# A change to a kernel

A Trainium2 kernel in Tile for eight cores. Each change is traced through the code before it is run; then its result is given, and at the end why.

## The inputs

From the reference program:

~~~python
D_MODEL = 1024
BATCH = 1
SEQ = 1024
DEPTH = 1
N_MLSTM_HEADS = 4
MLSTM_WIDTH = D_MODEL // 2
V_HEAD_DIM = MLSTM_WIDTH // N_MLSTM_HEADS
QK_HEAD_DIM = V_HEAD_DIM // 2
QK_WIDTH = N_MLSTM_HEADS * QK_HEAD_DIM
N_GATES = 4 * N_MLSTM_HEADS
CHUNK = 128
N_FOURIER_GROUPS = 4
FOURIER_WIDTH = D_MODEL - MLSTM_WIDTH
FOURIER_GROUP_DIM = FOURIER_WIDTH // N_FOURIER_GROUPS
MIX_WIDTH = MLSTM_WIDTH + FOURIER_WIDTH
IN_SPLITS = [QK_WIDTH, QK_WIDTH, MLSTM_WIDTH, MLSTM_WIDTH, FOURIER_WIDTH, N_GATES]
IN_COLS = sum(IN_SPLITS)
D_FF = 4 * D_MODEL
N_MOD = 6
ALPHA = (2 * DEPTH) ** 0.25
BETA = (8 * DEPTH) ** -0.25
LN_EPS = 1e-5
kernel_name = "hybrid_mlstm_fnet_deepnorm_adaln_block"
_first_inputs = setup_float32
_narrow_inputs = setup_float32
~~~

The reference program's inputs, by name, type and shape, before any split over the cores:

~~~text
x: bfloat16 [1, 1024, 1024]
c: bfloat16 [1, 1024]
w_ada: bfloat16 [1, 1024, 6144]
b_ada: bfloat16 [1, 6144]
w_in: bfloat16 [1, 1024, 2064]
b_gate: bfloat16 [1, 16]
mlstm_norm_w: bfloat16 [1, 512]
w_out: bfloat16 [1, 1024, 1024]
ln1_g: bfloat16 [1, 1024]
ln1_b: bfloat16 [1, 1024]
w_ff1: bfloat16 [1, 1024, 4096]
b_ff1: bfloat16 [1, 4096]
w_ff2: bfloat16 [1, 4096, 1024]
b_ff2: bfloat16 [1, 1024]
ln2_g: bfloat16 [1, 1024]
ln2_b: bfloat16 [1, 1024]
~~~

## The kernel

This version passes the check below. Parts that the changes do not touch are left out, as marked.

~~~python
import numpy as np
import ml_dtypes
import concourse.bass as bass
import concourse.tile as tile
from concourse import mybir
from concourse.libnrt import PhysicalAddress, get_dma_mask_from_physical, logical_to_physical_core_id
from concourse.kernels.custom_comms.operand import DstId, remote_transfer
F32 = mybir.dt.float32
BF = mybir.dt.bfloat16
ALU = mybir.AluOpType
ACT = mybir.ActivationFunctionType
AX = mybir.AxisListType
ALPHA = 2 ** 0.25
EPS = 1e-5
GROUP = [list(range(8))]
SHARE = {"fo": "P", "fq": "Sw", "rr": "wps", "x1p": "wp", "yy": "wp", "rx": "ln1_t", "h2": "xn", "x1": "qS"}
# ... lines 17 to 39 left out
def _send(cc, arm, dst_phys, src, dst, sem):
    pa = PhysicalAddress.from_phys(dst_phys)
    mask = get_dma_mask_from_physical(arm.pa.phys, dst_phys)
    cc.remote_dma_fused([remote_transfer(
# ... lines 44 to 46 left out
def _swap(tc, cc, src, dst, sem):
    n = 0
    for arm in tc.SwitchCoreId([mybir.EngineType.Pool], n=128):
        n = _send(cc, arm, _peer(arm.pa.phys), src, dst, sem)
    trig = cc.last_trigger
    cc.wait_inc(sem, n, acquire=[dst])
    return trig
def _join(tc, cc, pairs, sem):
    n = 0
    for arm in tc.SwitchCoreId([mybir.EngineType.Pool], n=256):
        h = arm.logical % 2
        n = 0
        for src, dst in pairs:
            for phys in (_peer(arm.pa.phys), arm.pa.phys):
                n += _send(cc, arm, phys, src, dst(h), sem)
    cc.wait_inc(sem, n, acquire=[dst(h) for _, dst in pairs for h in (0, 1)])
def kernel(tc, ins, outs):
    nc = tc.nc
    V, S, G, T = nc.vector, nc.scalar, nc.gpsimd, nc.tensor
# ... lines 66 to 70 left out
    pid = nc.sync.partition_id()
    head = pid // 2
# ... lines 73 to 86 left out
    d_t = nc.inline_tensor(np.ascontiguousarray(tt.reshape(128, -1)).astype(bf), name="c_t")
    d_cd = nc.inline_tensor(np.ascontiguousarray(cdt.reshape(64, -1)).astype(bf), name="c_cd")
    d_id = nc.inline_tensor(np.concatenate([np.eye(128), tri, tri.T, sel, neg16], 1).astype(bf), name="c_id")
    def after(later, earlier):
        tc.add_manual_dep(later.ins, earlier.ins.name, mybir.DependencyInfo(
            mybir.DependencyClass.Sync, mybir.DependencyReason.DATA), reason="order")
    with tc.tile_pool(name="sb", bufs=1) as sb, \
            tc.tile_pool(name="ps", bufs=8, space=bass.MemoryType.PSUM) as pp, \
            tc.manual_schedule(engines={mybir.EngineType.PE, mybir.EngineType.DVE, mybir.EngineType.Activation}):
        def bank(shape=(128, 512), dt=F32):
            return pp.tile(list(shape), dt, name="bank", tag="b")
        def st(shape, dt, name):
            return sb.tile(list(shape), dt, name=name, tag=SHARE.get(name, name))
# ... lines 100 to 105 left out
        w1t = st([128, 8, 2048], BF, "w1t")
        w2t = st([128, 16, 1024], BF, "w2t")
        rows = {}
        for nm, n in (("mlstm_norm_w", 512), ("ln1_g", 1024), ("ln1_b", 1024), ("ln2_g", 512), ("ln2_b", 512), ("b_ff2", 1024)):
            rows[nm] = st([128, n], BF, "r_" + nm)
        b1r = st([16, 128], BF, "b1r")
        hmo = st([128, 8, 128], BF, "hmo")
        hr = st([128, 8, 64], BF, "hr")
        abr = st([64, 8, 256], BF, "abr")
        modA = st([128, 8, 2], F32, "modA")
        modB = st([128, 8, 4], F32, "modB")
        epst = st([128, 1], F32, "epst")
        V.memset(epst[:], EPS)
# ... lines 119 to 128 left out
        badaB = st([1, 512], BF, "badaB")
        bg16 = st([128, 16], BF, "bg16")
        nc.gpsimd.dma_start(out=badaA[:], in_=b_ada[:, bass.ds(pidg * 256, 256)])
        wadaA = w2t[:, 4:6, :].rearrange("p a (b c) -> p (a b) c", c=256)
        wadaB = w2t[:, 0:4, :].rearrange("p a (b c) -> p (a b) c", c=512)
        wsrc = w_ada.rearrange("(p k) n -> p k n", k=8)
        nc.sync.dma_start(out=wadaA[:], in_=wsrc[:, :, bass.ds(pid * 256, 256)])
# ... lines 136 to 141 left out
        nc.sync.dma_start(out=wp[:, :, 0:64], in_=win_k[:, :, bass.ds(pid * 64 + 512, 64)])
        nc.sync.dma_start(out=wp[:, :, 64:128], in_=win_k[:, :, bass.ds(pid * 64 + 1536, 64)])
        nc.sync.dma_start(out=wp[:, :, 128:192], in_=win_k[:, :, bass.ds(head * 64, 64)])
        nc.sync.dma_start(out=wp[:, :, 192:256], in_=win_k[:, :, bass.ds(head * 64 + 256, 64)])
        nc.sync.dma_start(out=badaB[:], in_=b_ada[:, bass.ds(pid * 512 + 2048, 512)])
        dft = w2t[:, 12:16, :].rearrange("p a (b c) -> p a b c", c=512)
# ... lines 148 to 158 left out
        G.memset(Mx[:], 0.0)
# ... lines 160 to 163 left out
        G.memset(selE[:], 0.0)
        G.tensor_copy(out=selE[0:64, :, 0:64], in_=idt[0:64, 384:392].unsqueeze(2).broadcast_to([64, 8, 64]))
        G.tensor_copy(out=selE[64:128, :, 64:128], in_=idt[64:128, 392:400].unsqueeze(2).broadcast_to([64, 8, 64]))
        def warm(n):
            wb = bank()
            for _ in range(n):
                T.matmul(wb[:], lhsT=wz[:, 0:128], rhs=wz[:], start=True, stop=True)
        def ln_stats(src, name):
# ... lines 172 to 174 left out
            V.bn_stats(out=stt[:, 0], in_=src[:, 0:512])
            V.bn_stats(out=stt[:, 1], in_=src[:, 512:1024])
            V.bn_aggr(out=mv[:], in_=stt[:])
            S.activation(out=rs[:], in_=mv[:, 1:2], func=ACT.Ln, bias=epst[:])
            S.activation(out=rs[:], in_=rs[:], func=ACT.Exp, scale=-0.5)
            return mv, rs
        ce = st([128, 8], F32, "ce")
        S.activation(out=ce[:], in_=cvec[:], func=ACT.Exp, scale=-1.0)
        mv, rs = ln_stats(xs, "lnx")
        V.tensor_scalar(out=ce[:], in0=ce[:], scalar1=1.0, scalar2=None, op0=ALU.add)
        V.reciprocal(out=ce[:], in_=ce[:])
        cact = st([128, 8], BF, "cact")
        V.tensor_tensor(out=cact[:], in0=ce[:], in1=cvec[:], op=ALU.mult)
        xn = st([128, 1024], BF, "xn")
        V.tensor_scalar(out=xn[:], in0=xs[:], scalar1=mv[:, 0:1], scalar2=rs[:], op0=ALU.subtract, op1=ALU.mult)
        def gemv(w, b, n, pm, ms):
            for m in ms:
                for k in range(8):
                    T.matmul(pm[:, m:m + 1], lhsT=w[:, k, m * 128:(m + 1) * 128], rhs=cact[:, k:k + 1], start=(k == 0), stop=False)
                T.matmul(pm[:, m:m + 1], lhsT=b[0:1, m * 128:(m + 1) * 128], rhs=one1[:, 0:1], start=False, stop=True)
# ... lines 195 to 197 left out
        V.tensor_copy(out=cf[:, 0:3], in_=idt[:, 0:384].rearrange("p (a b) -> p a b", a=3))
        bigm = st([128, 2, 128], BF, "bigm")
        V.tensor_scalar(out=bigm[:], in0=cf[:, 1:3], scalar1=-30000.0, scalar2=30000.0, op0=ALU.mult, op1=ALU.add)
        for hf in range(2):
            pt = bank((128, 4, 128), BF)
# ... lines 203 to 205 left out
            if hf == 0:
                S.copy(out=hown[:, 0:4], in_=pt[:])
            else:
                V.tensor_copy(out=hown[:, 4:8], in_=pt[:])
        pm1 = bank((128, 2))
        gemv(wadaA, badaA, 2, pm1, (0, 1))
        modm = st([128, 2], F32, "modm")
        V.tensor_copy(out=modm[:], in_=pm1[:])
        V.memset(cf[:, 3], 1.0)
        V.tensor_copy(out=cf[:, 4], in_=idt[:, 127::-1])
        idf, triF, triB, ones, flip = [cf[:, i, :] for i in range(5)]
        negm = st([64, 16], F32, "negm")
        V.tensor_copy(out=negm[:], in_=idt[0:64, 400:416])
        selM = st([128, 2, 8], F32, "selM")
        G.tensor_copy(out=selM[:, 0], in_=selE[:, :, 0])
        G.tensor_copy(out=selM[:, 1], in_=selE[:, :, 64])
        def mask(d):
            Mb = bank((128, 4, 128))
            T.matmul(Mb[:], lhsT=idb, rhs=bigm[:, d, :].unsqueeze(1).broadcast_to([128, 4, 128]), start=True, stop=False, skip_group_check=True)
# ... lines 225 to 227 left out
        hall = [w1t[:, i, :].rearrange("p (b c) -> p b c", c=256) for i in range(4)]
# ... lines 229 to 234 left out
        with tc.collective(replica_groups=GROUP, shared_outs=[h_[:] for h_ in hall] + [modA[:], gall[:]], sems=6) as cc:
            def send_h(i):
                return cc.remote_dma_broadcast_einops(hall[i][:], hown[:, 2 * i:2 * i + 2].rearrange("p k s -> p (k s)"), remote_sem=cc.sems[2 + i], repeat="R p f -> S p R f")
            i0 = cc.remote_dma_broadcast_einops(modA[:], modm[:], remote_sem=cc.sems[0], repeat="R p f -> S p R f")
            ih = [send_h(0), send_h(1)]
            cc.wait_inc(cc.sems[0], i0, acquire=[modA[:]])
            mA = modA[:].rearrange("p r m -> p (r m)")
            V.tensor_scalar(out=sc1[:], in0=mA[:, 8:16], scalar1=1.0, scalar2=None, op0=ALU.add)
            w16s = st([128, 8, 16], BF, "w16s")
            V.tensor_tensor(out=w16s[:], in0=w16[:], in1=sc1[:].unsqueeze(2).broadcast_to([128, 8, 16]), op=ALU.mult)
            V.tensor_copy(out=shb[:], in_=mA[:, 0:8])
            pg = bank((128, 16))
# ... lines 247 to 250 left out
            pb = bank((128, 128))
# ... lines 252 to 254 left out
            S.copy(out=browB[:], in_=pb[:, 0:64])
            pq = bank((128, 1))
# ... lines 257 to 259 left out
            S.copy(out=bqk[:, 0:1], in_=pq[:, 0:1])
            S.mul(out=bqk[0:64, 1:2], in_=pq[0:64, 0:1], mul=0.125)
            scale_wp(0)
            scale_wp(1)
            V.tensor_tensor(out=gown[:], in0=pg[:], in1=bg16[:], op=ALU.add)
            for k in range(2, 8):
                scale_wp(k)
            i3 = cc.remote_dma_broadcast_einops(gall[:], gown[:], remote_sem=cc.sems[1], repeat="R p f -> S p R f")
            trig_g = cc.last_trigger
            ih += [send_h(2), send_h(3)]
            for i in range(4):
# ... lines 271 to 277 stand in the diff
        vz = [bank((128, 4, 128)), bank((128, 4, 128))]
        qk = bank()
        def proj(k, what="qv"):
            hv = hall[k // 2][:].rearrange("p r (k s) -> p r k s", k=2)
            if "q" in what:
                T.matmul(qk[:], lhsT=wps[:, k, 128:256], rhs=hv[:, bass.ds(halfp * 4, 4), k % 2, :], start=(k == 0), stop=(k == 7))
            if "v" in what:
                for b in range(8):
                    T.matmul(vz[b // 4][:, b % 4, :], lhsT=hv[:, b, k % 2, :], rhs=wps[:, k, 0:128], start=(k == 0 and b % 4 == 0), stop=(k == 7), skip_group_check=True)
# ... lines 287 to 289 left out
        V.tensor_copy(out=gates[:].rearrange("p d g (c o) -> p c (d g) o", o=1),
                      in_=gall[:].rearrange("p c (g h) -> p c g h", h=4)[:, :, :, bass.ds(headv, 1)])
# ... lines 292 to 294 left out
        V.scalar_tensor_tensor(out=af[:], in0=fgate, scalar=-1.0, in1=fgate, op0=ALU.mult, op1=ALU.max)
        S.activation(out=af[:], in_=af[:], func=ACT.Exp, scale=-1.0)
        S.activation(out=af[:], in_=af[:], func=ACT.Ln, bias=1.0)
        lf = st([128, 2, 8], F32, "lf")
        V.scalar_tensor_tensor(out=lf[:], in0=fgate, scalar=0.0, in1=af[:], op0=ALU.min, op1=ALU.subtract)
        onesv = cf[:, 3, 0:7]
        V.tensor_tensor_scan(out=px[:, 0, 1:8], data0=onesv, data1=lf[:, 0, 0:7], initial=0.0, op0=ALU.mult, op1=ALU.add)
        V.tensor_tensor_scan(out=px[:, 1, 6::-1], data0=onesv, data1=lf[:, 1, 7:0:-1], initial=0.0, op0=ALU.mult, op1=ALU.add)
        Fp = bank((128, 2, 8))
        T.matmul(Fp[:], lhsT=ones, rhs=px[:], start=True, stop=False, skip_group_check=True)
        for d, tr in ((0, triF), (1, triB)):
            T.matmul(Fp[:, d, :], lhsT=tr, rhs=lf[:, d, :], start=False, stop=(d == 1), skip_group_check=True)
        proj(2)
        Fs = st([128, 2, 8], F32, "Fs")
        V.tensor_copy(out=Fs[:], in_=Fp[:])
        a4 = a2[:, 0:144].rearrange("p (d x) -> p d x", x=72)[:, :, 0:64].rearrange("p d (b e) -> p d b e", e=32)[:, :, :, 0:8]
        V.tensor_tensor(out=a4, in0=igate.unsqueeze(2).broadcast_to([128, 2, 2, 8]), in1=Fs[:].unsqueeze(2).broadcast_to([128, 2, 2, 8]), op=ALU.subtract)
        At = bank((64, 128))
# ... lines 313 to 319 left out
        S.activation(out=ko[:], in_=qk[64:128, :], func=ACT.Identity, bias=bqk[64:128, 0:1])
        S.activation(out=qo[:], in_=qk[0:64, :], func=ACT.Identity, bias=bqk[0:64, 1:2], scale=0.125)
        Ml = st([64, 128], F32, "Ml")
        V.tensor_tensor_scan(out=Ml[:], data0=At[:], data1=zer[:], initial=0.0, op0=ALU.max, op1=ALU.max)
        dg = st([16, 16], F32, "dg")
        V.tensor_scalar(out=dg[:], in0=idf[0:16, 0:16], scalar1=Ml[0:16, 127:128], scalar2=None, op0=ALU.mult)
        Xp = bank((64, 16))
        T.matmul(Xp[:], lhsT=ones[0:16, 0:64], rhs=dg[:], start=True, stop=True)
        V.tensor_tensor(out=xm[:, 0:16], in0=Xp[:], in1=negm[:], op=ALU.add)
        pmx = st([64, 1], F32, "pmx")
        V.tensor_reduce(out=pmx[:], in_=xm[:], axis=AX.X, op=ALU.max)
        dgp = st([16, 16], F32, "dgp")
        V.tensor_scalar(out=dgp[:], in0=idf[0:16, 0:16], scalar1=pmx[0:16], scalar2=None, op0=ALU.mult)
        Md = st([64, 128], F32, "Md")
        DD = st([128, 128], BF, "DD")
        V.tensor_scalar(out=Md[:], in0=Ml[:], scalar1=pmx[:], scalar2=pmx[:], op0=ALU.max, op1=ALU.subtract)
        V.tensor_copy(out=DD[0:64], in_=Md[:])
        V.tensor_tensor(out=DD[32:64], in0=Md[32:64], in1=DD[32:64], op=ALU.subtract)
        V.tensor_copy(out=DD[64:128], in_=DD[0:64, ::-1])
        proj(3, "v")
        proj(4, "v")
        pmb = bank((128, 16))
        T.matmul(pmb[:], lhsT=ones[0:16, :], rhs=dgp[:], start=True, stop=True)
        exb = st([128, 2, 8], F32, "exb")
        V.tensor_tensor(out=exb[:], in0=a4[:, :, 0, :], in1=pmb[:].rearrange("p (d c) -> p d c", d=2), op=ALU.subtract)
        proj(5, "v")
        qT = st([128, 1024], BF, "qT")
        kT = st([64, 1024], BF, "kT")
        with tc.collective(replica_groups=GROUP, shared_outs=[qT[:], kT[:]], sems=1, alternate_barrier_sems=True) as cc:
            _join(tc, cc, [(ko[:], lambda h: kT[:, 512 * h:512 * h + 512]),
                                  (qo[:], lambda h: qT[0:64, 512 * h:512 * h + 512]),
                                  (qo[:], lambda h: qT[64:128, 512 * h:512 * h + 512])], cc.sems[0])
        S.copy(out=Atc[:], in_=At[:])
        nA = st([64, 128], F32, "nA")
        LA = st([128, 128], BF, "LA")
# ... lines 355 to 361 stand in the diff
            after(d_, qev)
        V.tensor_scalar(out=Mx[0:32], in0=Ml[0:32], scalar1=pmx[0:32], scalar2=None, op0=ALU.max)
        dg2 = st([16, 2, 16], F32, "dg2")
        V.tensor_scalar(out=dg2[:, 0], in0=idf[0:16, 0:16], scalar1=Mx[0:16, 127:128], scalar2=None, op0=ALU.mult)
        V.tensor_scalar(out=dg2[:, 1], in0=idf[0:16, 0:16], scalar1=Md[0:16, 127:128], scalar2=-1.0, op0=ALU.mult, op1=ALU.mult)
        V.tensor_copy(out=Mx[64:96], in_=Mx[0:32, ::-1])
        P = st([128, 2, 8, 128], BF, "P")
        eS = st([128, 1024], BF, "eS")
        qS = st([128, 1024], BF, "qS")
        def build_P(hf, d, full=False):
            Mb = masks.pop((hf, d)) if (hf, d) in masks else mask(d)
            if full:
                T.matmul(Mb[:], lhsT=LA[:], rhs=selE[:, 4 * hf:4 * hf + 4, 64 * d:64 * d + 1].broadcast_to([128, 4, 128]), start=False, stop=False, skip_group_check=True)
            for q in range(4):
                T.matmul(Mb[:, q, :], lhsT=selE[:, 4 * hf + q, 64 * d:64 * d + 1].broadcast_to([128, 128]), rhs=DD[:], start=False, stop=(q == 3), skip_group_check=True)
            if full:
                S.activation(out=P[:, d, 4 * hf:4 * hf + 4], in_=Mb[:], func=ACT.Exp, scale=-1.0)
            else:
                for q in range(4):
                    S.activation(out=P[:, d, 4 * hf + q], in_=Mb[:, q], func=ACT.Exp, scale=-1.0, bias=exb[:, d, 4 * hf + q:4 * hf + q + 1])
        def build_eS(hf):
            eb = bank((128, 4, 128))
            for q in range(4):
                T.matmul(eb[:, q, :], lhsT=selE[:, 4 * hf + q, :], rhs=DD[:], start=True, stop=True)
            S.activation(out=eS[:, 512 * hf:512 * hf + 512], in_=eb[:].rearrange("p a b -> p (a b)"), func=ACT.Exp, scale=-1.0)
        proj(6, "v")
        build_P(0, 0)
        V.tensor_tensor(out=LA[32:64], in0=nA[32:64], in1=LA[32:64], op=ALU.subtract)
        V.tensor_copy(out=LA[64:128], in_=LA[0:64, ::-1])
        xp = bank((128, 3, 16))
# ... lines 392 to 395 left out
        V.tensor_tensor(out=ex[:, 0].rearrange("p (d c) -> p d c", d=2), in0=a4[:, :, 0, :], in1=xp[:, 0, :].rearrange("p (d c) -> p d c", d=2), op=ALU.subtract)
        V.tensor_copy(out=ex[:, 1], in_=xp[:, 1])
        V.scalar_tensor_tensor(out=ex[:, 2], in0=Fs[:].rearrange("p d c -> p (d c)"), scalar=-1.0, in1=xp[:, 2], op0=ALU.mult, op1=ALU.subtract)
        S.activation(out=ex[:], in_=ex[:], func=ACT.Exp)
        zs = st([128, 8, 64], BF, "zs")
        for g in range(2):
            S.copy(out=zs[:, 4 * g:4 * g + 4], in_=vz[g][:, :, 64:128])
        exs = ex[:].rearrange("p w (d c) -> p w d c", d=2)
        build_P(1, 1)
        zp = st([128, 2, 4, 64], BF, "zp")
        for g in range(2):
            sl = slice(4 * g, 4 * g + 4)
            V.tensor_tensor(out=vaug[:, sl, 0:64], in0=vz[g][:, :, 0:64], in1=browB[:].unsqueeze(1).broadcast_to([128, 4, 64]), op=ALU.add)
        dec = st([128, 7], F32, "dec")
        flv = exs[:, 2].rearrange("p d c -> p c d")
        G.tensor_tensor(out=zp[:, 0], in0=zs[:, 0:4], in1=zs[:, 4:8], op=ALU.add)
        G.tensor_tensor(out=zp[:, 1], in0=zs[:, 0:4], in1=zs[:, 4:8], op=ALU.subtract)
        with tc.collective(replica_groups=GROUP, shared_outs=[abr[:], hr[:], modB[:]], sems=3) as cc:
            kp = bank((128, 8, 64), BF)
# ... lines 415 to 419 left out
            for d in range(2):
                V.tensor_tensor(out=wv[:, :, d, :], in0=vaug[:], in1=exs[:, 0, d, :].unsqueeze(2).broadcast_to([128, 8, 65]), op=ALU.mult)
            V.tensor_copy(out=dec[0:64, 1:7], in_=exs[0:64, 1, 0, 1:7])
            V.tensor_copy(out=dec[64:128, 1:7], in_=exs[64:128, 1, 1, 6:0:-1])
            Ssb = st([128, 8, 128], BF, "Ssb")
            for hf in range(2):
                sp = bank((128, 4, 128))
                for q in range(4):
                    cs = slice((4 * hf + q) * 128, (4 * hf + q) * 128 + 128)
                    T.matmul(sp[:, q, :], lhsT=kT[:, cs], rhs=qT[0:64, cs], start=True, stop=True)
                S.copy(out=Ssb[:, 4 * hf:4 * hf + 4], in_=sp[:])
            build_eS(0)
            build_eS(1)
            bz = bank((64, 1))
            for k in range(8):
# ... lines 435 to 452 stand in the diff
            for d_ in (
# ... lines 454 to 459 stand in the diff
            modb = st([128, 32], BF, "modb")
            g1b = st([128, 1024], BF, "g1b")
            g2b = st([128, 1024], BF, "g2b")
            def mod_row(dst, n0):
                for hf in range(2):
                    gb = bank((128, 4, 128))
                    for q in range(4):
                        n = n0 + 4 * hf + q
# ... lines 468 to 474 stand in the diff
                V.scalar_tensor_tensor(out=C[:, i], in0=C[:, i - 1], scalar=dec[:, i:i + 1], in1=kv[:, i], op0=ALU.mult, op1=ALU.add)
                if i == 3:
                    V.tensor_tensor(out=qS[:], in0=qT[:], in1=eS[:], op=ALU.mult)
                    V.tensor_copy(out=Cb[:, 0:4], in_=C[:, 0:4])
# ... lines 479 to 485 stand in the diff
            S.copy(out=ab[:, 4:8, 0, 0, :], in_=v4(Es[:, 256:0:-1]))
            S.activation(out=ab[:, 0, 0, 0, 0:1], in_=Es[:, 0:1], func=ACT.Identity, bias=bqk[0:64, 2:3])
            S.copy(out=ab[:, 0, 1, 0, 1:64], in_=Es[:, 257:320])
            S.copy(out=ab[:, 1:4, 1, 0, :], in_=v4(Es[:, 320:512]))
            S.mul(out=ab[:, 4, 1, 0, 1:64], in_=Es[:, 511:448:-1], mul=-1.0)
            S.mul(out=ab[:, 5:8, 1, 0, :], in_=v4(Es[:, 448:256:-1]), mul=-1.0)
            V.tensor_copy(out=ab[:, 0:4, 0, 1, :], in_=v4(Os[:, 0:256]))
            V.tensor_copy(out=ab[:, 4:8, 0, 1, :], in_=v4(Os[:, 255::-1]))
            V.tensor_copy(out=ab[:, 0:4, 1, 1, :], in_=v4(Os[:, 256:512]))
            ab_done = V.tensor_scalar(out=ab[:, 4:8, 1, 1, :], in0=v4(Os[:, 511:255:-1]), scalar1=-1.0, scalar2=None, op0=ALU.mult)
            def gate_o():
                op_ = bank()
# ... lines 498 to 500 left out
                S.activation(out=sg[:], in_=op_[:], func=ACT.Exp, scale=-1.0)
                S.activation(out=sg[:], in_=sg[:], func=ACT.Ln, bias=1.0)
                S.activation(out=sg[:], in_=sg[:], func=ACT.Exp, scale=-1.0)
# ... lines 504 to 507 left out
            def num(pairs):
                nb = [bank((128, 4, 65)) for _ in pairs]
                for q in range(4):
                    for (hf, d), b_ in zip(pairs, nb):
                        ch = 4 * hf + q
                        T.matmul(b_[:, q, :], lhsT=Sw[:, d, ch, :], rhs=vaug[:, ch, :], start=True, stop=(ch == 7 * d))
# ... lines 514 to 519 left out
            def div(nm):
                for hf in range(2):
                    sl = slice(4 * hf, 4 * hf + 4)
# ... lines 523 to 525 left out
                for hf in range(2):
                    sl = slice(4 * hf, 4 * hf + 4)
# ... lines 528 to 530 left out
                for hf in range(2):
                    sl = slice(4 * hf, 4 * hf + 4)
                    for d in range(2):
                        V.tensor_tensor(out=hd[:, sl, d], in0=nm[hf, d][:, :, 0:64], in1=den[:, sl, d].unsqueeze(2).broadcast_to([128, 4, 64]), op=ALU.mult)
                return V.tensor_tensor(out=hs_[:], in0=hd[:, :, 0], in1=hd[:, :, 1], op=ALU.add)
            def scale_wout(k, eng):
                return eng.tensor_tensor(out=wout[:, k], in0=wout[:, k], in1=g1b[:], op=ALU.mult)
            i1 = cc.remote_dma_broadcast_einops(abr[:], ab[:].rearrange("p r a w t -> p r (a w t)"), remote_sem=cc.sems[0], rearrange="R P S F -> S P R F")
            trig_ab = cc.last_trigger
            for d_ in (
                    nc.sync.dma_start(out=wout[:, 0:2], in_=wos[:, 0:2]),
# ... lines 542 to 562 stand in the diff
        after(nc.sync.dma_start(out=rows["ln1_b"][:], in_=ins["ln1_b"][:, :].broadcast_to([128, 1024])), hs_done)
        w1s = w1.rearrange("(k p) n -> p k n", p=128)
        w2s = w2.rearrange("(k p) n -> p k n", p=128)
        for i in range(4):
            d_ = nc.sync.dma_start(out=w1t[:, 2 * i:2 * i + 2], in_=w1s[:, 2 * i:2 * i + 2])
            after(d_, hs_done)
        sh2 = mB[:, 8:16]
        sc2 = st([128, 8], F32, "sc2")
        V.tensor_scalar(out=sc2[:], in0=mB[:, 16:24], scalar1=1.0, scalar2=None, op0=ALU.add)
        yT = st([128, 8, 128], BF, "yT")
        sg = gate_o()
        fp = bank((128, 4, 64, 2))
        abr4 = abr[:].rearrange("p (g j) (a w t) -> p g j a t w", j=2, a=2, w=2)
        for g in range(4):
# ... lines 577 to 583 stand in the diff
                hs = slice(512 * hf, 512 * hf + 512)
                T.matmul(mx[hf][:], lhsT=yT[:, k, :], rhs=wout[:, k, hs], start=(k == 4), stop=False)
        hrv = hr[:].rearrange("p (h j) e -> p h (j e)", j=2)
        hst = st([128, 4, 6], F32, "hst")
# ... lines 588 to 593 stand in the diff
            V.bn_aggr(out=hmv[:, h], in_=hst[:, h])
        S.activation(out=hrs[:].unsqueeze(2), in_=hmv[:, :, 1:2], func=ACT.Ln, bias=epst[:])
        S.activation(out=hrs[:], in_=hrs[:], func=ACT.Exp, scale=-0.5)
        gate = st([128, 512], BF, "gate")
        V.tensor_tensor(out=gate[:], in0=sg[:], in1=rows["mlstm_norm_w"][:], op=ALU.mult)
        scale_wout(0, V)
        hnb = st([128, 4], F32, "hnb")
        V.scalar_tensor_tensor(out=hnb[:].unsqueeze(2), in0=hmv[:, :, 0:1], scalar=-1.0, in1=hrs[:].unsqueeze(2), op0=ALU.mult, op1=ALU.mult)
        for h in range(4):
            if h < 2:
                V.tensor_scalar(out=yn[:, h], in0=hrv[:, h], scalar1=hmv[:, h, 0:1], scalar2=hrs[:, h:h + 1], op0=ALU.subtract, op1=ALU.mult)
            else:
                S.activation(out=yn[:, h], in_=hrv[:, h], func=ACT.Identity, scale=hrs[:, h:h + 1], bias=hnb[:, h:h + 1])
        scale_wout(1, V)
        V.tensor_tensor(out=yn[:], in0=yn[:], in1=gate[:].rearrange("p (h e) -> p h e", h=4), op=ALU.mult)
        yp = bank((128, 4, 128), BF)
# ... lines 610 to 617 stand in the diff
                self.s, self.q, self.c = st([128, 2], F32, name + "_s"), st([128, 2], F32, name + "_q"), st([128, 6], F32, name + "_c")
                self.junk = st([128, 512], BF, name + "_j")
                self.mean, self.rs = self.c[:, 1:2], self.c[:, 5:6]
            def half(self, hf, src):
                c = self.c
                if hf == 0:
                    V.tensor_scalar(out=c[:, 0:1], in0=self.s[:, 0:1], scalar1=-1.0 / (512 * 32), scalar2=None, op0=ALU.mult)
                else:
                    V.tensor_scalar(out=self.mean, in0=self.s[:, 0:1], scalar1=self.s[:, 1:2], scalar2=1.0 / 1024, op0=ALU.add, op1=ALU.mult)
                S.activation(out=self.junk[:], in_=src, func=ACT.Square, scale=1.0 / 32, bias=c[:, 0:1], accum_out=self.q[:, hf:hf + 1])
            def shift(self):
                c = self.c
                V.scalar_tensor_tensor(out=c[:, 2:3], in0=c[:, 0:1], scalar=32.0, in1=self.mean, op0=ALU.mult, op1=ALU.add)
                V.tensor_scalar(out=c[:, 3:4], in0=c[:, 2:3], scalar1=c[:, 2:3], scalar2=None, op0=ALU.mult)
            def finish(self):
                c = self.c
                V.tensor_scalar(out=c[:, 4:5], in0=self.q[:, 0:1], scalar1=self.q[:, 1:2], scalar2=c[:, 3:4], op0=ALU.add, op1=ALU.subtract)
                S.activation(out=self.rs, in_=c[:, 4:5], func=ACT.Ln, bias=epst[:])
                S.activation(out=self.rs, in_=self.rs, func=ACT.Exp, scale=-0.5)
        sa, sb_ = Stats("sa"), Stats("sc")
        for hf in range(2):
            hs = slice(512 * hf, 512 * hf + 512)
            for k in (0, 1, 2, 3):
                T.matmul(mx[hf][:], lhsT=yT[:, k, :], rhs=wout[:, k, hs], start=False, stop=(k == 3))
            V.scalar_tensor_tensor(out=x1p[:, hs], in0=xs[:, hs], scalar=ALPHA, in1=mx[hf][:], op0=ALU.mult, op1=ALU.add, accum_out=sa.s[:, hf:hf + 1])
            sa.half(hf, x1p[:, hs])
# ... lines 644 to 663 stand in the diff
        V.tensor_scalar(out=h2[:], in0=x1[:], scalar1=sb_.mean, scalar2=sb_.rs, op0=ALU.subtract, op1=ALU.mult)
        h2T = st([128, 8, 128], BF, "h2T")
        via_v = (0, 2, 4, 6, 7)
        tps = [bank((128, 5, 128), BF), bank((128, 3, 128), BF)]
        slot = {k: (0, via_v.index(k)) if k in via_v else (1, (1, 3, 5).index(k)) for k in range(8)}
        for k in range(8):
            T.transpose(tps[slot[k][0]][:, slot[k][1], :], h2[:, k * 128:(k + 1) * 128], idb)
        for k in range(8):
            src = tps[slot[k][0]][:, slot[k][1], :]
            if k in via_v:
                h2_done = V.tensor_scalar(out=h2T[:, k], in0=src, scalar1=sc2[:, k:k + 1], scalar2=sh2[:, k:k + 1], op0=ALU.mult, op1=ALU.add)
            else:
                S.activation(out=h2T[:, k], in_=src, func=ACT.Identity, scale=sc2[:, k:k + 1], bias=sh2[:, k:k + 1])
        h2P = st([128, 8, 128], BF, "h2P")
        with tc.collective(replica_groups=GROUP, shared_outs=[h2P[:]], sems=1, alternate_barrier_sems=True) as cc:
            _swap(tc, cc, h2T[:].rearrange("p k s -> p (k s)"), h2P[:].rearrange("p k s -> p (k s)"), cc.sems[0])
        after(nc.sync.dma_start(out=rows["b_ff2"][:], in_=ins["b_ff2"][:, :].broadcast_to([128, 1024])), h2_done)
        for i in range(4):
            after(nc.sync.dma_start(out=w2t[:, 4 * i:4 * i + 4], in_=w2s[:, 4 * i:4 * i + 4]), h2_done)
        for nm in ("ln2_g", "ln2_b"):
            for h in range(2):
                after(nc.sync.dma_start(out=rows[nm][64 * h:64 * h + 64], in_=ins[nm][:, 512 * h:512 * h + 512].broadcast_to([64, 512])), h2_done)
        rr = st([128, 1024], F32, "rr")
        G.tensor_tensor(out=rr[:], in0=g2b[:], in1=rows["b_ff2"][:], op=ALU.mult)
        def scale_w2(ks_, eng):
            for k in ks_:
                eng.tensor_tensor(out=w2t[:, k], in0=w2t[:, k], in1=g2b[:], op=ALU.mult)
        def ff1(hsrc, name, act, per_group):
# ... lines 692 to 701 stand in the diff
                        S.activation(out=r[:, qq], in_=fb[:, q], func=ACT.Relu, bias=b1f[:, qq:qq + 1])
                    else:
                        V.tensor_scalar(out=r[:, qq], in0=fb[:, q], scalar1=b1f[:, qq:qq + 1], scalar2=0.0, op0=ALU.add, op1=ALU.max)
                V.tensor_tensor(out=r[:, 4 * q4:4 * q4 + 4], in0=r[:, 4 * q4:4 * q4 + 4], in1=r[:, 4 * q4:4 * q4 + 4], op=ALU.mult)
                per_group(q4)
            return r
        scale_w2((3, 7, 11, 15), G)
        vk = [k for k in range(16) if k % 4 != 3]
        fo = ff1(h2T, "fo", (0, 2), lambda q: scale_w2(vk[2 * q - 2:2 * q], V) if q else None)
        fq = ff1(h2P, "fq", (1, 3), lambda q: scale_w2(vk[6 + 2 * q:8 + 2 * q], V))
        pm = st([128, 3, 128], F32, "pm")
        for h in range(2):
            V.tensor_tensor(out=pm[:, 0, 64 * h:64 * h + 64], in0=idf[:, 0:64], in1=idf[:, 64:128], op=ALU.add)
        V.tensor_scalar(out=pm[:, 1], in0=pm[:, 0], scalar1=-16.0, scalar2=None, op0=ALU.mult)
        V.scalar_tensor_tensor(out=pm[:, 2], in0=idf, scalar=32.0, in1=pm[:, 1], op0=ALU.mult, op1=ALU.add)
        rx = st([128, 2, 512], F32, "rx")
        for t in range(2):
            for h in range(2):
                ts, hs = slice(64 * t, 64 * t + 64), slice(512 * h, 512 * h + 512)
                V.scalar_tensor_tensor(out=rx[64 * h:64 * h + 64, t], in0=x1[ts, hs], scalar=ALPHA, in1=rr[ts, hs], op0=ALU.mult, op1=ALU.add)
        def ff2(r, t, between=None):
            yb = bank()
            for k in range(16):
                for h in range(2):
                    T.matmul(yb[64 * h:64 * h + 64], lhsT=r[:, k, 64 * t:64 * t + 64], rhs=w2t[:, k, 512 * h:512 * h + 512], start=(k == 0), stop=(k == 15))
                if between is not None:
                    between(k)
            return yb
        snd = st([128, 2, 512], BF, "snd")
# ... lines 731 to 761 stand in the diff
            for h, eng in enumerate(engs):
                eng.dma_start(out=outv[t][h, :, r0:r1, :], in_=src[64 * h:64 * h + 64])
        def collect(t):
            with tc.collective(replica_groups=GROUP, shared_outs=[fall[:, :, t]], sems=7, alternate_barrier_sems=True) as cc:
                for arm in tc.SwitchCoreId([mybir.EngineType.Pool], n=256):
                    rank = arm.logical % 8
                    base = arm.logical - rank
                    def phys(r):
                        return logical_to_physical_core_id(base + r, arm.node_id_4 & 1, trn_type="TRN2")
                    if rank:
                        _send(cc, arm, phys(0), fin[:, t], fall[:, rank, t], cc.sems[rank - 1])
                    else:
                        cc.wait_entry_barrier(synchronizes=[])
                        for r in range(1, 8):
# ... lines 776 to 802 stand in the diff
~~~

## The check

Each version is built for the chip and then run in the instruction-level simulator with its race detector on. The run must end, and the outputs must be finite and agree with the reference within bounds. A version can fail by a data race, a semaphore race, a deadlock, NaN or inf, wrong values, a read of memory that it has not written, or a refusal by the build. The simulator fills memory that was never written with NaN and refuses most reads of bytes that still belong to an earlier tile. Tile gives a tile its slot at its first write; tiles of one tag take their slots in the order in which the code first writes them, while other ready work may be reordered; a deadlock over slots is found when the kernel is built.

## Change 1, to the kernel above

~~~diff
--- before.py
+++ after.py
@@ -271,7 +271,7 @@
                 if i == 2:
                     cc.wait_inc(cc.sems[1], i3, acquire=[gall[:]])
                 cc.wait_inc(cc.sems[2 + i], ih[i], acquire=[hall[i][:]])
-        after(nc.sync.dma_start(out=dft[:], in_=d_t[:, :].rearrange("p (a b c) -> p a b c", a=4, b=2)), trig_g)
+        after(nc.sync.dma_start(out=wadaB[:], in_=wsrc[:, :, bass.ds(pid * 512 + 2048, 512)]), trig_g)
         wos = w_out.rearrange("(k p) n -> p k n", p=128)
         for k in range(8):
             G.tensor_scalar(out=hmo[:, k], in0=hown[:, k], scalar1=sc1[:, k:k + 1], scalar2=mA[:, k:k + 1], op0=ALU.mult, op1=ALU.add)
@@ -355,7 +355,7 @@
         qev = S.activation(out=nA[:], in_=Atc[:], func=ACT.Identity, bias=pmx[:], scale=-1.0)
         S.activation(out=LA[0:64], in_=Atc[:], func=ACT.Identity, bias=pmx[:], scale=-1.0)
         for d_ in (
-                nc.sync.dma_start(out=wadaB[:], in_=wsrc[:, :, bass.ds(pid * 512 + 2048, 512)]),
+                nc.sync.dma_start(out=dft[:], in_=d_t[:, :].rearrange("p (a b c) -> p a b c", a=4, b=2)),
                 nc.sync.dma_start(out=cdw[:], in_=d_cd[:, :].rearrange("p (a b c) -> p a b c", a=2, b=2)),
                 nc.sync.dma_start(out=wout[:, 4:8], in_=wos[:, 4:8]),
                 nc.sync.dma_start(out=wo[:, 0:4], in_=win_k[:, 0:4, 1024:1536])):
@@ -435,18 +435,12 @@
                 T.matmul(bz[:], lhsT=wp[:, k, 64:128], rhs=shb[:, k:k + 1], start=(k == 0), stop=(k == 7))
             S.mul(out=bqk[0:64, 2:3], in_=bz[:], mul=32.0)
             pm2 = bank((128, 4))
-            build_P(0, 1, True)
+            gemv(wadaB, badaB, 4, pm2, (0, 1, 2))
             kv = bank((128, 7, 65))
             for i in range(7):
                 T.matmul(kv[0:64, i, :], lhsT=ks[:, i, :], rhs=wv[:, i, 0, :], start=True, stop=True)
                 T.matmul(kv[64:128, i, :], lhsT=ks[:, 7 - i, :], rhs=wv[:, 7 - i, 1, :], start=True, stop=True)
-            eo = [bank(), bank()]
-            Es, Os = eo[0][0:64], eo[1][64:128]
-            for k in range(4):
-                for i, o in enumerate((Es, Os)):
-                    T.matmul(o, lhsT=zp[:, i, k, :], rhs=dft[:, k, i, :], start=(k == 0), stop=(k == 3))
-            build_P(1, 0, True)
-            gemv(wadaB, badaB, 4, pm2, (0, 1, 2, 3))
+            gemv(wadaB, badaB, 4, pm2, (3,))
             modm2 = st([128, 4], F32, "modm2")
             mev = S.copy(out=modm2[:], in_=pm2[:])
             i3 = cc.remote_dma_broadcast_einops(modB[:], modm2[:], remote_sem=cc.sems[2], repeat="R p f -> S p R f")
@@ -454,6 +448,13 @@
                     nc.sync.dma_start(out=wo[:, 4:8], in_=win_k[:, 4:8, 1024:1536]),
                     nc.sync.dma_start(out=rows["mlstm_norm_w"][:], in_=ins["mlstm_norm_w"][:, :].broadcast_to([128, 512]))):
                 after(d_, mev)
+            eo = [bank(), bank()]
+            Es, Os = eo[0][0:64], eo[1][64:128]
+            for k in range(4):
+                for i, o in enumerate((Es, Os)):
+                    T.matmul(o, lhsT=zp[:, i, k, :], rhs=dft[:, k, i, :], start=(k == 0), stop=(k == 3))
+            build_P(0, 1, True)
+            build_P(1, 0, True)
             C = st([128, 7, 65], F32, "C")
             Cb = st([128, 7, 65], BF, "Cb")
             Sw = st([128, 2, 8, 128], BF, "Sw")
@@ -468,7 +469,7 @@
                         T.matmul(gb[:, q, :], lhsT=modb[:, n:n + 1].broadcast_to([128, 128]), rhs=idb, start=True, stop=True)
                     S.activation(out=dst[:, 512 * hf:512 * hf + 512], in_=gb[:].rearrange("p a b -> p (a b)"), func=ACT.Identity, bias=1.0)
             def weigh(hf, d, eng):
-                eng.tensor_tensor(out=Sw[:, d, 4 * hf:4 * hf + 4], in0=Ssb[:, 4 * hf:4 * hf + 4], in1=P[:, d, 4 * hf:4 * hf + 4], op=ALU.mult)
+                return eng.tensor_tensor(out=Sw[:, d, 4 * hf:4 * hf + 4], in0=Ssb[:, 4 * hf:4 * hf + 4], in1=P[:, d, 4 * hf:4 * hf + 4], op=ALU.mult)
             weigh(0, 0, V)
             V.tensor_copy(out=C[:, 0], in_=kv[:, 0])
             for i in range(1, 7):
@@ -479,7 +480,7 @@
                     weigh(1, 1, V)
             V.tensor_copy(out=Cb[:, 4:7], in_=C[:, 4:7])
             weigh(0, 1, V)
-            weigh(1, 0, G)
+            hs_prev = weigh(1, 0, G)
             def v4(ap):
                 return ap.rearrange("p (r t) -> p r t", t=64)
             S.copy(out=ab[:, 0:4, 0, 0, :], in_=v4(Es[:, 0:256]))
@@ -542,21 +543,23 @@
                     nc.sync.dma_start(out=rows["ln1_g"][:], in_=ins["ln1_g"][:, :].broadcast_to([128, 1024])),
                     nc.sync.dma_start(out=b1r[:], in_=ins["b_ff1"][0].rearrange("(k p) -> k p", p=128))):
                 after(d_, ab_done)
+            cc.wait_inc(cc.sems[2], i3, acquire=[modB[:]])
+            mB = modB[:].rearrange("p r m -> p (r m)")
+            V.tensor_copy(out=modb[:], in_=mB)
+            mod_row(g1b, 0)
+            after(scale_wout(7, G), hs_prev)
             nm = {}
             for ps in ([(0, 0), (1, 1)], [(0, 1), (1, 0)]):
                 for p_, b_ in zip(ps, num(ps)):
                     nm[p_] = b_
-            cc.wait_inc(cc.sems[2], i3, acquire=[modB[:]])
-            mB = modB[:].rearrange("p r m -> p (r m)")
-            V.tensor_copy(out=modb[:], in_=mB)
-            mod_row(g1b, 0)
+            scale_wout(4, V)
             hs_done = div(nm)
             cc.wait_inc(cc.sems[0], i1, acquire=[abr[:]])
             i2 = cc.remote_dma_broadcast_einops(hr[:], hs_[:], remote_sem=cc.sems[1], rearrange="R P S F -> S P R F")
             trig_h = cc.last_trigger
-            for k in (4, 5):
-                scale_wout(k, V)
-            for k in (7, 6):
+            scale_wout(5, V)
+            scale_wout(6, V)
+            for k in (3, 2):
                 after(scale_wout(k, G), hs_done)
             cc.wait_inc(cc.sems[1], i2, acquire=[hr[:]])
         after(nc.sync.dma_start(out=wout[:, 2:4], in_=wos[:, 2:4]), hs_done)
@@ -577,7 +580,6 @@
             for j in range(2):
                 for q in range(2):
                     T.matmul(fp[:, g], lhsT=cdw[:, j, q, :], rhs=abr4[:, g, j, q], start=(j == 0 and q == 0), stop=(j == 1 and q == 1))
-        S.copy(out=yT[:, 4:8], in_=fp[:].rearrange("p g t w -> p g (t w)"))
         mx = [bank(), bank()]
         for k in (4, 5, 6, 7):
             for hf in range(2):
@@ -588,6 +590,7 @@
         hmv = st([128, 4, 2], F32, "hmv")
         hrs = st([128, 4], F32, "hrs")
         yn = st([128, 4, 128], BF, "yn")
+        V.tensor_copy(out=yT[:, 4:8], in_=fp[:].rearrange("p g t w -> p g (t w)"))
         for h in range(4):
             V.bn_stats(out=hst[:, h], in_=hrv[:, h])
         for h in range(4):
@@ -610,8 +613,6 @@
         for h in range(4):
             T.transpose(yp[:, h, :], yn[:, h, :], idb)
         V.tensor_copy(out=yT[:, 0:4], in_=yp[:])
-        scale_wout(2, V)
-        scale_wout(3, V)
         x1p = st([128, 1024], F32, "x1p")
         class Stats:
             def __init__(self, name):
@@ -644,20 +645,20 @@
         b1p = bank((128, 16), BF)
         T.transpose(b1p[:], b1r[:], idt[0:16, 0:16])
         b1f = st([128, 16], F32, "b1f")
-        mod_row(g2b, 24)
         warm(24)
         x1 = st([128, 1024], BF, "x1")
         t1 = st([128, 1024], F32, "ln1_t")
         H = [slice(0, 512), slice(512, 1024)]
-        sa.shift()
         for hf in range(2):
             V.scalar_tensor_tensor(out=t1[:, H[hf]], in0=x1p[:, H[hf]], scalar=sa.mean, in1=rows["ln1_g"][:, H[hf]], op0=ALU.subtract, op1=ALU.mult)
             if hf == 0:
+                sa.shift()
                 sa.finish()
         for hf in range(2):
             V.scalar_tensor_tensor(out=x1[:, H[hf]], in0=t1[:, H[hf]], scalar=sa.rs, in1=rows["ln1_b"][:, H[hf]], op0=ALU.mult, op1=ALU.add, accum_out=sb_.s[:, hf:hf + 1])
             sb_.half(hf, x1[:, H[hf]])
         S.copy(out=b1f[:], in_=b1p[:])
+        mod_row(g2b, 24)
         sb_.shift()
         sb_.finish()
         h2 = st([128, 1024], BF, "h2")
@@ -692,10 +693,10 @@
             r = st([128, 16, 128], BF, name)
             for q4 in range(4):
                 fb = bank((128, 4, 128))
-                for q in range(4):
+                for q, k in ([(q, k) for k in range(8) for q in range(4)] if q4 == 0 else [(q, k) for q in range(4) for k in range(8)]):
                     qq = 4 * q4 + q
-                    for k in range(8):
-                        T.matmul(fb[:, q, :], lhsT=w1t[:, k, qq * 128:qq * 128 + 128], rhs=hsrc[:, k, :], start=(k == 0), stop=(k == 7))
+                    st_ = (k == 0 and q == 0) if q4 == 0 else (k == 0)
+                    T.matmul(fb[:, q, :], lhsT=w1t[:, k, qq * 128:qq * 128 + 128], rhs=hsrc[:, k, :], start=st_, stop=(k == 7), skip_group_check=(q4 == 0))
                 for q in range(4):
                     qq = 4 * q4 + q
                     if q4 in act:
@@ -731,31 +732,38 @@
         rcv = st([128, 2, 512], BF, "rcv")
         yy = st([128, 2, 512], F32, "yy")
         fin = st([128, 2, 512], BF, "fin")
-        lc = st([128, 2, 8], F32, "lc")
+        lc = st([128, 2, 16], F32, "lc")
         junk = st([128, 512], BF, "fjunk")
         tf = st([128, 2, 512], F32, "tf")
         class Last:
-            def __init__(self, t, yb):
+            def __init__(self, t):
                 self.t, self.c = t, lc[:, t]
-                c = self.c
-                V.scalar_tensor_tensor(out=yy[:, t], in0=yb[:], scalar=1.0, in1=rx[:, t], op0=ALU.mult, op1=ALU.add, accum_out=c[:, 0:1])
-                V.tensor_scalar(out=c[:, 1:2], in0=c[:, 0:1], scalar1=-1.0 / (512 * 32), scalar2=None, op0=ALU.mult)
-                S.activation(out=junk[:], in_=yy[:, t], func=ACT.Square, scale=1.0 / 32, bias=c[:, 1:2], accum_out=c[:, 2:3])
+            def piece(self, i, yb):
+                c, t, cs = self.c, self.t, slice(256 * i, 256 * i + 256)
+                V.scalar_tensor_tensor(out=yy[:, t, cs], in0=yb, scalar=1.0, in1=rx[:, t, cs], op0=ALU.mult, op1=ALU.add, accum_out=c[:, i:i + 1])
+                if i == 0:
+                    V.tensor_scalar(out=c[:, 2:3], in0=c[:, 0:1], scalar1=-1.0 / (256 * 32), scalar2=None, op0=ALU.mult)
+                S.activation(out=junk[:, cs], in_=yy[:, t, cs], func=ACT.Square, scale=1.0 / 32, bias=c[:, 2:3], accum_out=c[:, 3 + i:4 + i])
+                if i == 1:
+                    V.tensor_scalar(out=c[:, 5:6], in0=c[:, 0:1], scalar1=c[:, 1:2], scalar2=-1.0 / (512 * 32), op0=ALU.add, op1=ALU.mult)
+                    V.tensor_scalar(out=c[:, 6:7], in0=c[:, 2:3], scalar1=c[:, 5:6], scalar2=512 ** 0.5, op0=ALU.subtract, op1=ALU.mult)
+                    V.tensor_scalar(out=c[:, 7:8], in0=c[:, 6:7], scalar1=c[:, 6:7], scalar2=-1.0, op0=ALU.mult, op1=ALU.mult)
             def means(self):
                 c = self.c
                 mp = bank((128, 2))
                 for i in range(2):
-                    T.matmul(mp[:, i:i + 1], lhsT=pm[:, 1 + i, :], rhs=c[:, 1:2], start=True, stop=True)
-                V.tensor_copy(out=c[:, 3:5], in_=mp[:])
-                V.tensor_scalar(out=c[:, 5:6], in0=c[:, 4:5], scalar1=c[:, 4:5], scalar2=EPS, op0=ALU.mult, op1=ALU.add)
-                V.scalar_tensor_tensor(out=tf[:, self.t], in0=yy[:, self.t], scalar=c[:, 3:4], in1=rows["ln2_g"][:], op0=ALU.subtract, op1=ALU.mult)
+                    T.matmul(mp[:, i:i + 1], lhsT=pm[:, 1 + i, :], rhs=c[:, 5:6], start=True, stop=True)
+                V.tensor_copy(out=c[:, 8:10], in_=mp[:])
+                V.tensor_scalar(out=c[:, 10:11], in0=c[:, 9:10], scalar1=c[:, 9:10], scalar2=EPS, op0=ALU.mult, op1=ALU.add)
+                V.scalar_tensor_tensor(out=tf[:, self.t], in0=yy[:, self.t], scalar=c[:, 8:9], in1=rows["ln2_g"][:], op0=ALU.subtract, op1=ALU.mult)
             def finish(self):
                 c, t = self.c, self.t
                 vp = bank((128, 1))
-                T.matmul(vp[:], lhsT=pm[:, 0, :], rhs=c[:, 2:3], start=True, stop=True)
-                S.activation(out=c[:, 6:7], in_=vp[:], func=ACT.Ln, bias=c[:, 5:6])
-                S.activation(out=c[:, 7:8], in_=c[:, 6:7], func=ACT.Exp, scale=-0.5)
-                V.scalar_tensor_tensor(out=fin[:, t], in0=tf[:, t], scalar=c[:, 7:8], in1=rows["ln2_b"][:], op0=ALU.mult, op1=ALU.add)
+                for n, i in enumerate((3, 7, 4)):
+                    T.matmul(vp[:], lhsT=pm[:, 0, :], rhs=c[:, i:i + 1], start=(n == 0), stop=(n == 2))
+                S.activation(out=c[:, 11:12], in_=vp[:], func=ACT.Ln, bias=c[:, 10:11])
+                S.activation(out=c[:, 12:13], in_=c[:, 11:12], func=ACT.Exp, scale=-0.5)
+                V.scalar_tensor_tensor(out=fin[:, t], in0=tf[:, t], scalar=c[:, 12:13], in1=rows["ln2_b"][:], op0=ALU.mult, op1=ALU.add)
         fall = w1t[:, 0:4, :].rearrange("p a (b t c) -> p (a b) t c", t=2, c=512)
         outv = out.rearrange("(r t p) (h c) -> t h p r c", t=2, p=64, h=2)
         def store(engs, t, r0, r1, src):
@@ -776,27 +784,36 @@
                             n = bin(get_dma_mask_from_physical(phys(r), phys(0))).count("1")
                             cc.wait_inc(cc.sems[r - 1], n, acquire=[fall[:, r, t]])
         def step(k):
-            if k == 4:
+            if k == 6:
                 la.means()
-            if k == 8:
+            if k == 9:
                 la.finish()
         with tc.collective(replica_groups=GROUP, shared_outs=[rcv[:]], sems=2, alternate_barrier_sems=True) as cc:
             S.copy(out=snd[:, 0], in_=ff2(fq, 0)[:])
             _swap(tc, cc, snd[:, 0], rcv[:, 0], cc.sems[0])
             V.tensor_tensor(out=rx[:, 0], in0=rx[:, 0], in1=rcv[:, 0], op=ALU.add)
-            la = Last(0, ff2(fo, 0))
+            la = Last(0)
+            ya = ff2(fo, 0)
+            for i in range(2):
+                la.piece(i, ya[:, 256 * i:256 * i + 256])
             yb = ff2(fq, 1, step)
             S.copy(out=snd[:, 1], in_=yb[:])
             _swap(tc, cc, snd[:, 1], rcv[:, 1], cc.sems[1])
         store((nc.sync, nc.sync), 0, 0, 1, fin[:, 0:1])
         collect(0)
         V.tensor_tensor(out=rx[:, 1], in0=rx[:, 1], in1=rcv[:, 1], op=ALU.add)
-        lb = Last(1, ff2(fo, 1))
+        lb = Last(1)
+        for i in range(2):
+            yb = bank((128, 256))
+            for k in range(16):
+                for h in range(2):
+                    T.matmul(yb[64 * h:64 * h + 64], lhsT=fo[:, k, 64:128], rhs=w2t[:, k, 512 * h + 256 * i:512 * h + 256 * i + 256], start=(k == 0), stop=(k == 15))
+            lb.piece(i, yb[:])
         lb.means()
         lb.finish()
         for r0, r1 in ((1, 4), (4, 8)):
             store((nc.sync, nc.sync), 0, r0, r1, fall[:, r0:r1, 0])
         store((nc.sync, nc.scalar), 1, 0, 1, fin[:, 1:2])
         collect(1)
-        for r0, r1 in ((1, 4), (4, 6), (6, 8)):
+        for r0, r1 in ((1, 4), (4, 8)):
             store((nc.sync, nc.scalar), 1, r0, r1, fall[:, r0:r1, 1])
~~~

### Trace

**Step 1. The hunks, in order.**
- 271 and 355: the loads of `wadaB` (`w2t[:, 0:4]`) and `dft` (`w2t[:, 12:16]`) trade places, one behind `trig_g`, the other behind `qev`.
- 435/454: `gemv` on `pm2` moves before `kv` (column 3 after it). The `eo` matmuls and the two full `build_P` calls move after the `modB` send `i3`.
- 468/479: `weigh` returns its instruction and `hs_prev` is the Pool one.
- 542: the `cc.sems[2]` wait, `modb` and `mod_row(g1b, 0)` move before `num`. `scale_wout` becomes 7 on Pool, 4 on Vector, then 5 and 6 on Vector, then 3 and 2 on Pool, all inside the collective.
- 577/588: the `fp` evacuation to `yT[:, 4:8]` moves from Scalar to Vector, after `mx` in text.
- 610: `scale_wout(2, V)` and `scale_wout(3, V)` go away.
- 644: `mod_row(g2b, 24)` and `sa.shift()` move.
- 692: `ff1` interleaves q and k for q4 = 0, with one start flag.
- 731/776: `Last` works in two 256-column pieces; `lc` grows to 16 columns; the last stores merge.

**Step 2. The swapped loads.** Does either consumer run before its load in the text? `gemv(wadaB, ...)` stands in the third collective, after both load sites. The `eo` matmuls read `dft` after `qev`'s loop. The slices 0:4 and 12:16 are disjoint, and neither meets `wadaA` at 4:6. Both loads precede their readers, so Tile's dependency tracking covers the reads.

**Step 3. `pm2` and the new PE order.** `gemv` for m = 0 starts column 0 at k = 0 and ends with the bias matmul. The m = 1 start clears the bank's written-bits, but column 0 is finished and its data stays. Column 3 starts after the `kv` matmuls, which sit in another bank. `modm2` copies all four columns afterwards. No partial sum is lost. `badaB` is loaded near the top.

Banks: live tiles here are `pm2`, `kv`, two `eo` and the two masks of the full builds, if those are held early, which makes six of eight. `vz` was last read by the `vaug` addition. The creation of `masks` is left out, but the set live at `eo` is no larger than before. `kv` is freed by the C recurrence, which needs neither mask. No slot cycle shows.

**Step 4. `mod_row(g1b, 0)` before `num`.** It needs `modB`, whose send `i3` is issued before `i1` and awaited on its own semaphore `cc.sems[2]`. The send depends on `modm2`, hence on `pm2`, and not on `num`. Its two banks are released by the Scalar activation into `g1b`, before the four `num` banks are needed. The wait has an increment that does not depend on it, so no hang shows.

**Step 5. The `wout` slices, by k.** Each `scale_wout(k)` reads and writes `wout[:, k]` and reads `g1b`. The printed loads are:
- `nc.sync.dma_start(out=wout[:, 4:8], in_=wos[:, 4:8])`, behind `qev`: k = 4 to 7.
- `nc.sync.dma_start(out=wout[:, 0:2], in_=wos[:, 0:2])`, behind `ab_done`: k = 0, 1.
- `after(nc.sync.dma_start(out=wout[:, 2:4], in_=wos[:, 2:4]), hs_done)`, after the collective: k = 2, 3.

k = 7 and 4 run after `mod_row(g1b, 0)`, so both operands are written. k = 5 and 6 likewise. k = 0 and 1 are scaled later by Vector, after their load.

Who writes `wout[:, 3]` before the new `for k in (3, 2): after(scale_wout(k, G), hs_done)`? The loop stands inside the `with`, before `cc.wait_inc(cc.sems[1], i2, ...)`. The load of 2:4 is the first line after that block. In the text order from which Tile takes its dependencies, the scaling comes first: it reads unloaded bytes, and the load becomes a later write that must wait for it (write after read and write). The dependency on `hs_done` orders the multiply after `div`, not after the load.

The old calls `scale_wout(2, V)` and `scale_wout(3, V)` stood after `V.tensor_copy(out=yT[:, 0:4], in_=yp[:])`, well past the load, and they are deleted.

**Step 6. Could another line have filled slices 2 and 3?** The declaration of `wout` is left out. `SHARE` names no tile `wout`, and the visible loads divide its eight slices exactly as 4:8, 0:2 and 2:4, so nothing printed fills 2:4 earlier. If the storage were a view of something older, the multiply would read foreign bytes instead. In every case the later load replaces the scaled values, so k = 2 and 3 would enter `mx` without the `g1b` factor. The first event, though, is the Pool multiply on bytes not yet written, which the simulator holds as NaN.

**Step 7. `yT[:, 4:8]` and the Stats reorder.** The evacuation of `fp` now follows the `for k in (4, 5, 6, 7)` matmuls in the text? The hunk at 577 removes the Scalar copy before `mx = [bank(), bank()]`, and the matmuls read `yT[:, k, :]` for k = 4 to 7 right after. The new Vector copy stands after `yn`, later than those matmuls. So `yT[:, 4:8]` is also read before any write: `yT` is declared just above at `yT = st([128, 8, 128], BF, "yT")` and no printed line fills it before. This is a second fault of the same kind, on PE, in an uninitialised tile, and its NaN would go into `mx` and on. The Vector copy comes later in the text and is made to wait for these reads, so no rescheduling rescues it.

`sa.shift()` reads `c[:, 0:1]` and the mean, both set by `half`, before `finish` reads `c[:, 3:4]`. Sound. `g2b` is still written before `rr` reads it.

**Step 8. `ff1` and `Last`.** For q4 = 0 only (k = 0, q = 0) starts and clears the bank; q = 1 to 3 at k = 0 find clear bits and overwrite, and later k accumulate, as the Trainium skill's PSUM page states for groups on disjoint columns. In `Last`, column 7 is −512·(m − m0)²/1024, and columns 3, 7 and 4 sum in `vp` to the centred square sum. Columns run to 12 of 16. `lb` gives each 256-column piece its own bank. All operands are written before use.

**Step 9. Weighing.** Two reads of unwritten bytes stand: `wout[:, 3]` and `wout[:, 2]` on Pool, then `yT[:, 4:8]` on PE. Both hold on every schedule, since the loading or copying instruction comes later in text and is made to wait. The `wout` read comes first. NaN in the outputs would be the later sign of the `yT` read, and missing scaling a third. The forecast is a failure by reading memory that was never written.

Verdict before the run: it reads memory that it has not written, or goes out of bounds (chance of passing: 2 in 100).

### Result

The version read memory that it had not written, or went out of bounds.

~~~text
concourse.bass_interp.WorkerFailure: Worker process crashed during simulation: 1 (exit code 1), 2 (exit code 1), 3 (exit code 1), 4 (exit code 1), 5 (exit code 1), 6 (exit code 1), 7 (exit code 1), 8 (exit code 1)
Worker 1 raised RuntimeError: Attempt to read data for sbuf tensor wout_115 (id: 10) accessed memory that's uninitialized
(The other workers' errors are in this exception's `raised`, and on stderr.)
~~~

## Trying a fix

Step 5 found it: the uninitialized wout_115 in Worker 1's message is wout[:, 3], scaled on Pool before the text loads 2:4. Step 7's yT[:, 4:8] is the same slip. A repair must put each write before its first reader.

~~~diff
--- before.py
+++ after.py
@@ -560,8 +560,8 @@
             scale_wout(5, V)
             scale_wout(6, V)
+            after(nc.sync.dma_start(out=wout[:, 2:4], in_=wos[:, 2:4]), hs_done)
             for k in (3, 2):
                 after(scale_wout(k, G), hs_done)
             cc.wait_inc(cc.sems[1], i2, acquire=[hr[:]])
-        after(nc.sync.dma_start(out=wout[:, 2:4], in_=wos[:, 2:4]), hs_done)
         after(nc.sync.dma_start(out=rows["ln1_b"][:], in_=ins["ln1_b"][:, :].broadcast_to([128, 1024])), hs_done)
         w1s = w1.rearrange("(k p) n -> p k n", p=128)
@@ -581,4 +581,5 @@
                 for q in range(2):
                     T.matmul(fp[:, g], lhsT=cdw[:, j, q, :], rhs=abr4[:, g, j, q], start=(j == 0 and q == 0), stop=(j == 1 and q == 1))
+        V.tensor_copy(out=yT[:, 4:8], in_=fp[:].rearrange("p g t w -> p g (t w)"))
         mx = [bank(), bank()]
         for k in (4, 5, 6, 7):
@@ -591,5 +592,4 @@
         hrs = st([128, 4], F32, "hrs")
         yn = st([128, 4, 128], BF, "yn")
-        V.tensor_copy(out=yT[:, 4:8], in_=fp[:].rearrange("p g t w -> p g (t w)"))
         for h in range(4):
             V.bn_stats(out=hst[:, h], in_=hrv[:, h])
~~~

The load of wout[:, 2:4] now precedes both Pool multiplies in the text, so they wait for its data, and the Vector copy of fp precedes the mx matmuls that read yT[:, 4:8]. No tile or bank is added, and the load keeps its dependency on hs_done. The remaining risk is a fault that the crash hid, in the reordered third collective or in the left-out lines; the arithmetic of Last and ff1 recounts correctly. Chance of passing: 84 in 100.

The patched version passed the check.

The pass confirms the two moves together; neither was run alone, and no chip ran it. They cure both faults in place. The message names `wout_115` without a slice, so "is wout[:, 3]" is only inferred. The order on Vector is that of change 1, in which the `fp` copy already stood before `bn_stats`; the patch only puts that copy before the `mx` matmuls in the text. The two multiplies could instead have moved below the load, outside the collective.

## Why change 1 failed

Tile takes its dependencies from written order, as the code and Tile's tracking show. A multiply written before the load of its slice has no writer to wait for, and the load becomes a later write that waits for the multiply. `hs_done` orders both behind `div` only. Before the change, `scale_wout(2, V)` and `scale_wout(3, V)` stood well after the load.

A chip would be expected to give wrong values (not run): the load overwrites the scaled garbage, and slices 2 and 3 reach `mx` without `g1b`.

The trace in hindsight. The forecast was right, and by the right cause: step 5 decided it by listing the three loads against each `scale_wout`.

Step 3 is false in "the set live at `eo` is no larger than before" if the masks are held early, which rests on left-out lines. In written order, `pm2` was then first written after `eo`, and `build_P(0, 1, True)` had used its mask: four banks (`kv`, two `eo`, one mask). After the change there are five, with both masks; the six of the step count `pm2`, which `modm2` has copied out by then. The patched version keeps that order and passed, so the banks fit.

Step 9's "NaN in the outputs would be the later sign" and step 7's "its NaN would go into `mx` and on" are likely false: the simulator raised at a `wout` read, and would likely raise at `yT` too (not run). The second fault, `yT[:, 4:8]`, follows from the written order; no message shows it. Step 9's "The `wout` read comes first" was asserted from text order across two engines; the message bears it out.

To carry over. When a change moves an in-place scaling of a weight slice earlier, check for each index that its load is written before the scaling; a manual dependency on some other instruction does not stand in for that load.
